# A change to a kernel

A Trainium2 kernel in Tile. Each change is traced through the code before it is run; then its result is given, and at the end why.

## The reference

~~~python
import numpy as np
def setup_inputs():
    N, E, D = 512, 65536, 1024
    return {
        "features": np.random.randn(N, D).astype(np.float32),
        "src": np.random.randint(0, N, size=(E,)).astype(np.int64),
        "dst": np.random.randint(0, N, size=(E,)).astype(np.int64),
        "w": np.random.randn(D, D).astype(np.float32),
    }
def reference(features, src, dst, w):
    N, D = features.shape
    src_feat = features[src]
    msg = src_feat @ w
    out = np.zeros((N, D), dtype=np.float32)
    np.add.at(out, dst, msg)
    return out.astype(np.float32)
import numpy as _np_drawn
_drawn = setup_inputs
def setup_inputs():
    _np_drawn.random.seed(125018694)
    return _drawn()
~~~

## The kernel

This version passes the check below.

~~~python
from contextlib import ExitStack
import concourse.bass as bass
import concourse.tile as tile
from concourse import bass_utils, mybir
from concourse._compat import with_exitstack
FP = mybir.dt.float32
FPH = mybir.dt.float16
BF = mybir.dt.bfloat16
I32 = mybir.dt.int32
U32 = mybir.dt.uint32
I16 = mybir.dt.int16
U8 = mybir.dt.uint8
F8 = mybir.dt.float8e5
ALU = mybir.AluOpType
ACTF = mybir.ActivationFunctionType
P = 128
N_NODES = 512
D = 1024
E = 65536
NCOLS = E // P
XCOLS = NCOLS + 2
CHUNKS = [64, 64, 112, 112, 104, 58]
FIRST = 2
CMAX = max(CHUNKS)
LANES = 8
WORD_BITS = (0x1F3 << 9) | 0x1DF
@with_exitstack
def kernel_body(
    ctx: ExitStack,
    tc: tile.TileContext,
    features: bass.AP,
    src: bass.AP,
    dst: bass.AP,
    w: bass.AP,
    out: bass.AP,
):
    nc = tc.nc
    N, Dm = features.shape
    E_ = src.shape[0]
    assert (N, Dm, E_) == (N_NODES, D, E), (N, Dm, E_)
    NS = N // P
    ND = Dm // P
    assert sum(CHUNKS) == XCOLS
    sb = ctx.enter_context(tc.tile_pool(name="mp_sb", bufs=1))
    psum = ctx.enter_context(tc.tile_pool(name="mp_psum", bufs=7, space=bass.MemoryType.PSUM))
    psum1 = ctx.enter_context(tc.tile_pool(name="mp_psum1", bufs=1, space=bass.MemoryType.PSUM))
    ring_ctx = tc.tile_pool(name="mp_ring", bufs=2)
    ring = ring_ctx.__enter__()
    ctx.enter_context(tc.manual_schedule())
    vec, act, pe, pool = nc.vector, nc.scalar, nc.tensor, nc.gpsimd
    src_raw = sb.tile([P, XCOLS, 2], I32, name="src_raw")
    dst_raw = sb.tile([P, XCOLS, 2], I32, name="dst_raw")
    src_v = src.rearrange("(p j) -> p j", p=P).bitcast(I32).rearrange("p (j t) -> p j t", t=2)
    dst_v = dst.rearrange("(p j) -> p j", p=P).bitcast(I32).rearrange("p (j t) -> p j t", t=2)
    starts = [sum(CHUNKS[:t]) for t in range(len(CHUNKS))]
    ca = starts[FIRST]
    nc.sync.dma_start(src_raw[:, 0:ca, :], src_v[:, 0:ca, :])
    nc.sync.dma_start(dst_raw[:, 0:ca, :], dst_v[:, 0:ca, :])
    ident = sb.tile([P, P], FPH, name="ident")
    pool.memset(ident[:], 1.0)
    pool.affine_select(ident[:], ident[:], pattern=[[-1, P]], compare_op=ALU.is_equal,
                       fill=0.0, base=0, channel_multiplier=1)
    f_sb = sb.tile([P, NS, D], FPH, name="f_sb")
    f_v = features.rearrange("(a i j) d -> i a j d", a=32, i=NS, j=4)
    for i in range(NS):
        pool.dma_start(f_sb[:, i, :], f_v[i])
    w_sb = sb.tile([P, ND, D], FPH, name="w_sb")
    w_v = w.rearrange("(m p) d -> p m d", p=P)
    pool.dma_start(w_sb[:, 0:4, 0:512], w_v[:, 0:4, 0:512])
    pool.dma_start(src_raw[:, ca:NCOLS, :], src_v[:, ca:, :])
    pool.dma_start(dst_raw[:, ca:NCOLS, :], dst_v[:, ca:, :])
    pool.dma_start(w_sb[:, 4:8, 0:512], w_v[:, 4:8, 0:512])
    pool.dma_start(w_sb[:, :, 512:D], w_v[:, :, 512:D])
    ones = sb.tile([P, ca], I32, name="ones")
    vec.memset(ones[:], 1)
    vec.memset(src_raw[:, NCOLS:XCOLS, :], -1)
    vec.memset(dst_raw[:, NCOLS:XCOLS, :], 0)
    u_t = sb.tile([P, XCOLS], I32, name="u_t")
    sh_t = sb.tile([P, XCOLS], I32, name="sh_t")
    e_t = sb.tile([P, XCOLS], I32, name="e_t")
    v_t = sb.tile([P, XCOLS], I32, name="v_t")
    vs_t = sb.tile([P, XCOLS], I32, name="vs_t")
    vd_t = sb.tile([P, ca], I32, name="vd_t")
    wi_t = sb.tile([P, XCOLS], I32, name="wi_t")
    dl_t = sb.tile([P, ca], I32, name="dl_t")
    kx_t = sb.tile([P, XCOLS, 4], I32, name="kx_t")
    lx_t = sb.tile([P, ca, 4], I32, name="lx_t")
    dk_t = sb.tile([P, XCOLS], I32, name="dk_t")
    z_t = sb.tile([P, CMAX, 4], I32, name="z_t")
    far_t = sb.tile([P, CMAX, LANES], FP, name="far_t")
    top = sb.tile([P, 1], FP, name="top")
    vec.memset(top[:], 158.0 * 8388608.0)
    bits_t = sb.tile([P, CMAX, LANES], I32, name="bits_t")
    pack_t = sb.tile([P, NCOLS], I32, name="pack_t")
    pair_t = sb.tile([P, NCOLS // 2], I32, name="pair_t")
    m_t = sb.tile([P, NCOLS // 2], I32, name="m_t")
    def codes(a, b):
        s, d = src_raw[:, a:b, 0], dst_raw[:, a:b, 0]
        vec.tensor_scalar(u_t[:, a:b], d, 1, 16, op0=ALU.logical_shift_right, op1=ALU.bitwise_and)
        vec.scalar_tensor_tensor(u_t[:, a:b], s, 12, u_t[:, a:b],
                                 op0=ALU.bitwise_and, op1=ALU.bitwise_or)
        act.activation(v_t[:, a:b], u_t[:, a:b], ACTF.Copy, bias=36.0, scale=3.0)
        vec.tensor_scalar(sh_t[:, a:b], s, 3, 3, op0=ALU.bitwise_and, op1=ALU.logical_shift_left)
        vec.tensor_scalar(e_t[:, a:b], d, 31 if b <= ca else 0x1DF, None, op0=ALU.bitwise_and)
    def values(a, b):
        if b <= ca:
            vec.tensor_tensor(vd_t[:, a:b], ones[:, a:b], e_t[:, a:b],
                              op=ALU.logical_shift_left)
        vec.tensor_tensor(vs_t[:, a:b], v_t[:, a:b], sh_t[:, a:b], op=ALU.logical_shift_left)
    def find_pairs(a, b):
        vec.scalar_tensor_tensor(pack_t[:, a:b], src_raw[:, a:b, 0], 9, dst_raw[:, a:b, 0],
                                 op0=ALU.logical_shift_left, op1=ALU.bitwise_or)
        act.activation(m_t[:, a // 2:b // 2], pack_t[:, a + 1:b:2], ACTF.Copy, bias=262144.0)
        pr = pair_t[:, a // 2:b // 2]
        vec.tensor_tensor(pr, pack_t[:, a:b:2], pack_t[:, a + 1:b:2], op=ALU.bitwise_xor)
        vec.tensor_scalar(pr, pr, WORD_BITS, None, op0=ALU.bitwise_and)
    def part_pairs(a, b):
        odd = vs_t[:, a + 1:b:2]
        vec.scalar_tensor_tensor(odd, pair_t[:, a // 2:b // 2], 0, odd,
                                 op0=ALU.not_equal, op1=ALU.mult)
    def take_out():
        mf = sb.tile([P, 1], FP, name="mf")
        mi = sb.tile([P, 1], I32, name="mi")
        vec.scalar_tensor_tensor(m_t[:], pair_t[:], 0, m_t[:], op0=ALU.is_equal, op1=ALU.mult,
                                 accum_out=mf[:])
        vec.tensor_copy(mi[:], mf[:])
        vec.tensor_scalar(src_raw[:, NCOLS:NCOLS + 1, 0], mi[:], 9, 512,
                          op0=ALU.logical_shift_right, op1=ALU.bitwise_xor)
        vec.tensor_scalar(dst_raw[:, NCOLS:NCOLS + 1, 0], mi[:], 511, None,
                          op0=ALU.bitwise_and)
    def lanes(to, key, x, k):
        act.activation(key, x, ACTF.Copy, bias=-(0.5 - 0.5 ** (k + 1)), scale=0.5 ** k)
        for l in range(0, LANES, 2):
            act.activation(to[:, :, l // 2], key, ACTF.Copy,
                           bias=-float(l + 65536 * (l + 1)), scale=65537.0)
    def s_lanes(a, b):
        lanes(kx_t[:, a:b], wi_t[:, a:b], src_raw[:, a:b, 0], 4)
    def d_lanes(a, b):
        lanes(lx_t[:, a:b], dl_t[:, a:b], dst_raw[:, a:b, 0], 6)
    def d_words(a, b):
        n = b - a
        act.activation(dk_t[:, a:b], e_t[:, a:b], ACTF.Copy, bias=-240.0)
        for l in range(0, LANES, 2):
            act.activation(z_t[:, :n, l // 2], dk_t[:, a:b], ACTF.Copy, scale=-65537.0,
                           bias=(64.0 * l + 31 - 240) * 65537 + 65536 * 65)
        act.activation(far_t[:, :n], z_t[:, :n].bitcast(I16), ACTF.Abs)
        act.activation(bits_t[:, :n], far_t[:, :n], ACTF.Relu, scale=-8388608.0, bias=top[:])
        xo = ring.tile([P, CMAX, LANES], I32, name="xo", tag="xo")
        act.activation(xo[:, :n].bitcast(U32), bits_t[:, :n].bitcast(FP), ACTF.Copy)
        return xo
    cpack_ps = psum1.tile([P, 256], FP, name="cpack_ps", padded_shape=[P, 512])
    def onehots(a, n, xo=None):
        b = a + n
        so = ring.tile([P, CMAX, 32], I32, name="so", tag="so")
        do = ring.tile([P, CMAX, 64], I32, name="do", tag="do")
        if xo is None:
            xo = ring.tile([P, CMAX, LANES], I32, name="xo", tag="xo")
            vec.scalar_tensor_tensor(
                xo[:, :n, :], lx_t[:, a:b].bitcast(I16), 0,
                vd_t[:, a:b].unsqueeze(2).broadcast_to([P, n, LANES]),
                op0=ALU.is_equal, op1=ALU.mult)
        kx = kx_t[:, a:b].bitcast(I16)
        vsb = vs_t[:, a:b].unsqueeze(2).broadcast_to([P, n, LANES])
        for p in range(32 // LANES):
            vec.scalar_tensor_tensor(
                so[:, :n, p * LANES:(p + 1) * LANES], kx, p * LANES, vsb,
                op0=ALU.is_equal, op1=ALU.mult)
        for k in range(8):
            o = do[:, :n, k * LANES:(k + 1) * LANES]
            if k <= 6:
                vec.tensor_scalar(o, xo[:, :n, :], 6 - k, 0x40404040,
                                  op0=ALU.logical_shift_left, op1=ALU.bitwise_and)
            else:
                vec.tensor_scalar(o, xo[:, :n, :], 1, 0x40404040,
                                  op0=ALU.logical_shift_right, op1=ALU.bitwise_and)
        return so, do
    def count(a, n, so, do):
        for c in range(0, n, 2):
            pe.matmul(
                cpack_ps[:],
                so[:, c:c + 2, :].bitcast(F8),
                do[:, c:c + 2, :].bitcast(F8),
                start=(a + c == 0),
                stop=(a + c == XCOLS - 2),
                perf_mode=mybir.MatmulPerfMode.DoubleRow,
                skip_group_check=True,
            )
    def idle(n):
        idle_ps = psum.tile([P, P], FP, name="idle_ps", tag="ps", padded_shape=[P, 512])
        for _ in range(n):
            pe.matmul(idle_ps[:], ident[:], ident[:], start=True, stop=True)
    ft_sb = sb.tile([P, ND, NS, P], FPH, name="ft_sb")
    fw_sb = sb.tile([P, NS, D], FPH, name="fw_sb")
    def transposes():
        for m2 in range(0, ND, 2):
            t_ps = psum.tile([P, 2, NS, P], FPH, name="t_ps", tag="ps")
            for m in range(2):
                for i in range(NS):
                    pe.transpose(t_ps[:, m, i, :], f_sb[:, i, (m2 + m) * P:(m2 + m + 1) * P],
                                 ident[:])
            act.copy(ft_sb[:, m2:m2 + 2], t_ps[:])
    def project(h, groups):
        ps = [psum.tile([P, 512], FP, name="p_ps", tag="ps") for _ in groups]
        for m in range(ND):
            for i, p_ps in zip(groups, ps):
                pe.matmul(p_ps[:], ft_sb[:, m, i, :], w_sb[:, m, h * 512:(h + 1) * 512],
                          start=(m == 0), stop=(m == ND - 1))
        for i, p_ps in zip(groups, ps):
            act.copy(fw_sb[:, i, h * 512:(h + 1) * 512], p_ps[:])
    c0 = CHUNKS[0]
    idle(72)
    codes(0, ca)
    s_lanes(0, c0)
    d_lanes(0, c0)
    find_pairs(0, ca)
    values(0, ca)
    part_pairs(0, ca)
    s_lanes(c0, ca)
    d_lanes(c0, ca)
    transposes()
    so, do = onehots(0, c0)
    count(0, c0, so, do)
    so, do = onehots(c0, ca - c0)
    spans = [(a, a + n) for a, n in zip(starts, CHUNKS)]
    s_lanes(*spans[2])
    find_pairs(ca, NCOLS)
    take_out()
    codes(ca, XCOLS)
    xos = {2: d_words(*spans[2])}
    s_lanes(*spans[3])
    values(ca, XCOLS)
    part_pairs(ca, NCOLS)
    project(0, range(NS))
    xos[3] = d_words(*spans[3])
    count(c0, ca - c0, so, do)
    for i in range(NS):
        if i == 2:
            s_lanes(*spans[4])
        project(1, [i])
    s_lanes(*spans[5])
    for t in range(FIRST, len(CHUNKS)):
        so, do = onehots(starts[t], CHUNKS[t], xos[t])
        if t + 2 < len(CHUNKS):
            xos[t + 2] = d_words(*spans[t + 2])
        count(starts[t], CHUNKS[t], so, do)
    idle(32)
    ring_ctx.__exit__(None, None, None)
    late = ctx.enter_context(tc.tile_pool(name="mp_late", bufs=1))
    cp_i = late.tile([P, 2, P], I32, name="cp_i")
    fld = late.tile([P, 4, NS, P], I32, name="fld")
    ct_sb = late.tile([P, 4, NS, P], FPH, name="ct_sb")
    accs = late.tile([P, 8], FP, name="accs")
    cp_v = cpack_ps.rearrange("p (b h lj) -> p h b lj", b=8, h=2)
    quarters = [(0, 0), (1, 0), (0, 1), (1, 1)]
    for q, (jd, lh) in enumerate(quarters):
        if jd == 0:
            vec.tensor_scalar(cp_i[:, lh].rearrange("p (b lj) -> p b lj", b=8), cp_v[:, lh],
                              32.0, None, op0=ALU.mult)
        for i in range(NS):
            vec.tensor_scalar(fld[:, q, i, :].rearrange("p (lj b) -> p lj b", b=8),
                              cp_i[:, lh].rearrange("p (b lj) -> p lj b", b=8),
                              3 * (i + 4 * jd), 7,
                              op0=ALU.logical_shift_right, op1=ALU.bitwise_and)
        act.activation(ct_sb[:, q], fld[:, q], ACTF.Copy, accum_out=accs[:, q:q + 1])
    mx_i = late.tile([P, 1], I32, name="mx_i")
    s1 = late.tile([P, 1], FP, name="s1")
    one_f = late.tile([P, 1], FP, name="one_f")
    lost = late.tile([1, 1], I32, name="lost")
    vec.memset(one_f[:], 1.0)
    vec.tensor_reduce(mx_i[:], cp_i[:], axis=mybir.AxisListType.XY, op=ALU.max)
    vec.tensor_scalar(accs[:, 4:5], mx_i[:], float(1 << 24), -4194304.0,
                      op0=ALU.is_ge, op1=ALU.mult)
    out_v = out.rearrange("(h l j r) d -> h j l r d", h=2, l=4, j=2)
    for q, (jd, lh) in enumerate(quarters):
        out_sb = late.tile([P, D], FP, name=f"out_sb{q}")
        for h in range(2):
            o_ps = psum.tile([P, 512], FP, name="o_ps", tag="ps")
            for i in range(NS):
                pe.matmul(o_ps[:], ct_sb[:, q, i, :], fw_sb[:, i, h * 512:(h + 1) * 512],
                          start=(i == 0), stop=(i == NS - 1))
            o = out_sb[:, h * 512:(h + 1) * 512]
            if h == 0:
                act.copy(o, o_ps[:])
            else:
                vec.tensor_copy(o, o_ps[:])
            nc.sync.dma_start(out_v[lh, jd][:, :, h * 512:(h + 1) * 512], o)
        if q == 0:
            vec.tensor_reduce(s1[:], accs[:, 0:5], axis=mybir.AxisListType.X, op=ALU.add)
        if q == 1:
            sum_ps = psum.tile([1, 1], FP, name="sum_ps", tag="ps", padded_shape=[P, 512])
            pe.matmul(sum_ps[:], s1[:], one_f[:], start=True, stop=True)
            vec.tensor_scalar(lost[:], sum_ps[:], float(E), None, op0=ALU.not_equal)
    flag = nc.values_load(lost[0:1, 0:1], min_val=0, max_val=1)
    with tc.If(flag > 0):
        general_path(tc, psum, features, w, out, src_raw, dst_raw)
def general_path(tc, psum, features, w, out, src_raw, dst_raw):
    nc = tc.nc
    vec, pe = nc.vector, nc.tensor
    NS, ND = N_NODES // P, D // P
    with tc.tile_pool(name="gp_sb", bufs=1) as gp:
        f32 = gp.tile([P, NS, D], FP, name="gp_f")
        nc.gpsimd.dma_start(f32[:], features.rearrange("(i p) d -> p i d", p=P))
        w32 = gp.tile([P, ND, D], FP, name="gp_w")
        nc.gpsimd.dma_start(w32[:], w.rearrange("(m p) d -> p m d", p=P))
        iota = gp.tile([P, N_NODES], FP, name="gp_iota")
        row = gp.tile([P, 1], FP, name="gp_row")
        vec.memset(iota[:], 1.0)
        vec.memset(row[:], -1.0)
        vec.tensor_tensor_scan(iota[:], iota[:], iota[:], row[:], op0=ALU.mult, op1=ALU.add)
        ks = gp.tile([P, NCOLS], FP, name="gp_ks")
        kd = gp.tile([P, NCOLS], FP, name="gp_kd")
        vec.tensor_copy(ks[:], src_raw[:, 0:NCOLS, 0])
        vec.tensor_copy(kd[:], dst_raw[:, 0:NCOLS, 0])
        zero = gp.tile([P, N_NODES], BF, name="gp_zero")
        vec.memset(zero[:], 0.0)
        c_ps = [psum.tile([P, N_NODES], FP, name=f"gp_c{i}", tag="ps") for i in range(NS)]
        for i in range(NS):
            pe.matmul(c_ps[i][:], zero[:, 0:P], zero[:], start=True, stop=False,
                      skip_group_check=True)
        so = gp.tile([P, N_NODES], BF, name="gp_so")
        do = gp.tile([P, N_NODES], BF, name="gp_do")
        with tc.For_i(0, NCOLS, 1) as c:
            vec.tensor_scalar(so[:], iota[:], ks[:, bass.ds(c, 1)], None, op0=ALU.is_equal)
            vec.tensor_scalar(do[:], iota[:], kd[:, bass.ds(c, 1)], None, op0=ALU.is_equal)
            for i in range(NS):
                pe.matmul(c_ps[i][:], so[:, i * P:(i + 1) * P], do[:], start=False, stop=False,
                          skip_group_check=True)
        for i in range(NS):
            pe.matmul(c_ps[i][:], zero[:, 0:P], zero[:], start=False, stop=True,
                      skip_group_check=True)
        c32 = gp.tile([P, NS, N_NODES], FP, name="gp_c32")
        for i in range(NS):
            vec.tensor_copy(c32[:, i, :], c_ps[i][:])
        at32 = gp.tile([P, ND, N_NODES], FP, name="gp_at")
        for m in range(ND):
            a_ps = psum.tile([P, N_NODES], FP, name="gp_aps", tag="ps")
            for i in range(NS):
                pe.matmul(a_ps[:], f32[:, i, m * P:(m + 1) * P], c32[:, i, :],
                          start=(i == 0), stop=(i == NS - 1))
            vec.tensor_copy(at32[:, m, :], a_ps[:])
        for q in range(NS):
            for h in range(2):
                o_ps = psum.tile([P, 512], FP, name="gp_ops", tag="ps")
                for m in range(ND):
                    pe.matmul(o_ps[:], at32[:, m, q * P:(q + 1) * P],
                              w32[:, m, h * 512:(h + 1) * 512],
                              start=(m == 0), stop=(m == ND - 1))
                o_sb = gp.tile([P, 512], FP, name="gp_o", bufs=2)
                vec.tensor_copy(o_sb[:], o_ps[:])
                nc.gpsimd.dma_start(out[q * P:(q + 1) * P, h * 512:(h + 1) * 512], o_sb[:])
_INS = ['features', 'src', 'dst', 'w']
_OUTS = [((512, 1024), 'float32')]
def kernel(**inputs):
    import numpy as _np
    import concourse.bacc as _bacc
    import concourse.tile as _tile
    from concourse import mybir as _mybir
    from concourse.bass_utils import run_bass_kernel_spmd as _run
    nc = _bacc.Bacc("TRN2", target_bir_lowering=False, num_devices=1)
    arrays, args = {}, []
    for name in _INS:
        a = _np.ascontiguousarray(inputs[name])
        if a.dtype.kind in "iu":
            a = a.astype(_np.int64)
        arrays[f"in_{name}_dram"] = a
        args.append(nc.dram_tensor(f"in_{name}_dram", a.shape, _mybir.dt.from_np(a.dtype), kind="ExternalInput").ap())
    for i, (shape, dtype) in enumerate(_OUTS):
        dt = _mybir.dt.from_np(_np.dtype(dtype))
        args.append(nc.dram_tensor(f"out_{i}_dram", shape, dt, kind="ExternalOutput").ap())
    with _tile.TileContext(nc) as tc:
        kernel_body(tc, *args)
    r = _run(nc, [arrays], core_ids=[0])
    got = tuple(r.results[0][f"out_{i}_dram"] for i in range(len(_OUTS)))
    return got[0]
~~~

## The check

Each version is built for the chip and then run in the instruction-level simulator with its race detector on. The run must end, and the outputs must be finite and agree with the reference within bounds. A version can fail by a data race, a semaphore race, a deadlock, NaN or inf, wrong values, a read of memory that it has not written, or a refusal by the build. The simulator fills memory that was never written with NaN and refuses most reads of bytes that still belong to an earlier tile. Tile gives a tile its slot at its first write; tiles of one tag take their slots in the order in which the code first writes them, while other ready work may be reordered; a deadlock over slots is found when the kernel is built. The race detector takes semaphore waits and drains, with what follows from them, as order. Queue order serves between TensorE's matmuls and transposes, except in the row-tile case below; on another engine it does not order a compute instruction's write after an earlier compute instruction's read, whatever the distance. It also counts as data races, when nothing orders them, two engines on one PSUM bank and 32-partition quadrant, reads included; two matmuls from different row tiles of one tiling mode into one bank and quadrant; and two Pool instructions in which different Q7 cores both read or both write the same 16 partitions, the cores being counted from each operand's start partition. A wait on an engine's compute instruction covers its earlier compute instructions. Most reads of SBUF or PSUM bytes last written under another tensor's name are refused, padding included.

## Change 1, to the kernel above

~~~diff
--- before.py
+++ after.py
@@ -19,7 +19,7 @@
 E = 65536
 NCOLS = E // P
 XCOLS = NCOLS + 2
-CHUNKS = [64, 64, 112, 112, 104, 58]
+CHUNKS = [40, 64, 112, 104, 88, 66, 40]
 FIRST = 2
 CMAX = max(CHUNKS)
 LANES = 8
@@ -60,6 +60,14 @@
     pool.memset(ident[:], 1.0)
     pool.affine_select(ident[:], ident[:], pattern=[[-1, P]], compare_op=ALU.is_equal,
                        fill=0.0, base=0, channel_multiplier=1)
+    ones = sb.tile([P, ca], I32, name="ones")
+    top = sb.tile([P, 1], FP, name="top")
+    blank = sb.tile([P, 512], FPH, name="blank")
+    pool.memset(ones[:], 1)
+    pool.memset(top[:], 158.0 * 8388608.0)
+    pool.memset(src_raw[:, NCOLS:XCOLS, :], -1)
+    pool.memset(dst_raw[:, NCOLS:XCOLS, :], 0)
+    vec.memset(blank[:], 0.0)
     f_sb = sb.tile([P, NS, D], FPH, name="f_sb")
     f_v = features.rearrange("(a i j) d -> i a j d", a=32, i=NS, j=4)
     for i in range(NS):
@@ -71,10 +79,6 @@
     pool.dma_start(dst_raw[:, ca:NCOLS, :], dst_v[:, ca:, :])
     pool.dma_start(w_sb[:, 4:8, 0:512], w_v[:, 4:8, 0:512])
     pool.dma_start(w_sb[:, :, 512:D], w_v[:, :, 512:D])
-    ones = sb.tile([P, ca], I32, name="ones")
-    vec.memset(ones[:], 1)
-    vec.memset(src_raw[:, NCOLS:XCOLS, :], -1)
-    vec.memset(dst_raw[:, NCOLS:XCOLS, :], 0)
     u_t = sb.tile([P, XCOLS], I32, name="u_t")
     sh_t = sb.tile([P, XCOLS], I32, name="sh_t")
     e_t = sb.tile([P, XCOLS], I32, name="e_t")
@@ -88,8 +92,6 @@
     dk_t = sb.tile([P, XCOLS], I32, name="dk_t")
     z_t = sb.tile([P, CMAX, 4], I32, name="z_t")
     far_t = sb.tile([P, CMAX, LANES], FP, name="far_t")
-    top = sb.tile([P, 1], FP, name="top")
-    vec.memset(top[:], 158.0 * 8388608.0)
     bits_t = sb.tile([P, CMAX, LANES], I32, name="bits_t")
     pack_t = sb.tile([P, NCOLS], I32, name="pack_t")
     pair_t = sb.tile([P, NCOLS // 2], I32, name="pair_t")
@@ -186,9 +188,9 @@
                 skip_group_check=True,
             )
     def idle(n):
-        idle_ps = psum.tile([P, P], FP, name="idle_ps", tag="ps", padded_shape=[P, 512])
+        idle_ps = psum.tile([P, 512], FP, name="idle_ps", tag="ps")
         for _ in range(n):
-            pe.matmul(idle_ps[:], ident[:], ident[:], start=True, stop=True)
+            pe.matmul(idle_ps[:], blank[:, 0:P], blank[:], start=True, stop=True)
     ft_sb = sb.tile([P, ND, NS, P], FPH, name="ft_sb")
     fw_sb = sb.tile([P, NS, D], FPH, name="fw_sb")
     def transposes():
@@ -208,10 +210,10 @@
         for i, p_ps in zip(groups, ps):
             act.copy(fw_sb[:, i, h * 512:(h + 1) * 512], p_ps[:])
     c0 = CHUNKS[0]
-    idle(72)
-    codes(0, ca)
+    idle(14)
     s_lanes(0, c0)
     d_lanes(0, c0)
+    codes(0, ca)
     find_pairs(0, ca)
     values(0, ca)
     part_pairs(0, ca)
@@ -237,13 +239,13 @@
         if i == 2:
             s_lanes(*spans[4])
         project(1, [i])
-    s_lanes(*spans[5])
+    s_lanes(spans[5][0], XCOLS)
     for t in range(FIRST, len(CHUNKS)):
         so, do = onehots(starts[t], CHUNKS[t], xos[t])
         if t + 2 < len(CHUNKS):
             xos[t + 2] = d_words(*spans[t + 2])
         count(starts[t], CHUNKS[t], so, do)
-    idle(32)
+    idle(5)
     ring_ctx.__exit__(None, None, None)
     late = ctx.enter_context(tc.tile_pool(name="mp_late", bufs=1))
     cp_i = late.tile([P, 2, P], I32, name="cp_i")
@@ -251,45 +253,74 @@
     ct_sb = late.tile([P, 4, NS, P], FPH, name="ct_sb")
     accs = late.tile([P, 8], FP, name="accs")
     cp_v = cpack_ps.rearrange("p (b h lj) -> p h b lj", b=8, h=2)
+    out_v = out.rearrange("(h l c r) d -> h c r l d", h=2, l=4, c=2)
     quarters = [(0, 0), (1, 0), (0, 1), (1, 1)]
-    for q, (jd, lh) in enumerate(quarters):
-        if jd == 0:
-            vec.tensor_scalar(cp_i[:, lh].rearrange("p (b lj) -> p b lj", b=8), cp_v[:, lh],
-                              32.0, None, op0=ALU.mult)
-        for i in range(NS):
-            vec.tensor_scalar(fld[:, q, i, :].rearrange("p (lj b) -> p lj b", b=8),
-                              cp_i[:, lh].rearrange("p (b lj) -> p lj b", b=8),
-                              3 * (i + 4 * jd), 7,
-                              op0=ALU.logical_shift_right, op1=ALU.bitwise_and)
-        act.activation(ct_sb[:, q], fld[:, q], ACTF.Copy, accum_out=accs[:, q:q + 1])
     mx_i = late.tile([P, 1], I32, name="mx_i")
     s1 = late.tile([P, 1], FP, name="s1")
     one_f = late.tile([P, 1], FP, name="one_f")
     lost = late.tile([1, 1], I32, name="lost")
+    junk = late.tile([P, NS * P], FPH, name="junk")
+    o_ps = {}
+    def convert(lh):
+        vec.tensor_scalar(cp_i[:, lh].rearrange("p (b lj) -> p b lj", b=8), cp_v[:, lh],
+                          32.0, None, op0=ALU.mult)
+    def fields(q):
+        jd, lh = quarters[q]
+        for i in range(NS):
+            vec.tensor_scalar(fld[:, q, i, :].rearrange("p (j b l) -> p j b l", j=4, b=8),
+                              cp_i[:, lh].rearrange("p (b l j) -> p j b l", b=8, l=4),
+                              3 * (i + 4 * jd), 7,
+                              op0=ALU.logical_shift_right, op1=ALU.bitwise_and)
+    def cast(q):
+        act.activation(ct_sb[:, q], fld[:, q], ACTF.Copy, accum_out=accs[:, q:q + 1])
+    def product(q, a, b):
+        o_ps[q, a] = psum.tile([P, b - a], FP, name="o_ps", tag="ps", padded_shape=[P, 512])
+        for i in range(NS):
+            pe.matmul(o_ps[q, a][:], ct_sb[:, q, i, :], fw_sb[:, i, a:b],
+                      start=(i == 0), stop=(i == NS - 1))
+    def deliver(eng, q, a, b, queue=nc.sync):
+        jd, lh = quarters[q]
+        o = late.tile([P, b - a], FP, name=f"o{q}_{a}")
+        (act.copy if eng is act else vec.tensor_copy)(o[:], o_ps[q, a][:])
+        queue.dma_start(out_v[lh, jd][:, :, a:b], o[:])
     vec.memset(one_f[:], 1.0)
+    convert(0)
+    fields(0)
+    for i in range(NS):
+        act.copy(ct_sb[:, 0, i, :], fld[:, 0, i, :])
+    product(0, 0, 512)
+    product(0, 512, D)
+    fields(1)
+    cast(1)
+    act.activation(junk[:], ct_sb[:, 0], ACTF.Copy, accum_out=accs[:, 0:1])
+    product(1, 0, 512)
+    product(1, 512, D)
+    deliver(vec, 0, 0, 512)
+    deliver(act, 0, 512, D)
+    convert(1)
+    fields(2)
+    cast(2)
+    product(2, 0, 512)
+    product(2, 512, D)
+    deliver(vec, 1, 0, 512)
+    deliver(act, 1, 512, D)
+    fields(3)
+    cast(3)
     vec.tensor_reduce(mx_i[:], cp_i[:], axis=mybir.AxisListType.XY, op=ALU.max)
     vec.tensor_scalar(accs[:, 4:5], mx_i[:], float(1 << 24), -4194304.0,
                       op0=ALU.is_ge, op1=ALU.mult)
-    out_v = out.rearrange("(h l j r) d -> h j l r d", h=2, l=4, j=2)
-    for q, (jd, lh) in enumerate(quarters):
-        out_sb = late.tile([P, D], FP, name=f"out_sb{q}")
-        for h in range(2):
-            o_ps = psum.tile([P, 512], FP, name="o_ps", tag="ps")
-            for i in range(NS):
-                pe.matmul(o_ps[:], ct_sb[:, q, i, :], fw_sb[:, i, h * 512:(h + 1) * 512],
-                          start=(i == 0), stop=(i == NS - 1))
-            o = out_sb[:, h * 512:(h + 1) * 512]
-            if h == 0:
-                act.copy(o, o_ps[:])
-            else:
-                vec.tensor_copy(o, o_ps[:])
-            nc.sync.dma_start(out_v[lh, jd][:, :, h * 512:(h + 1) * 512], o)
-        if q == 0:
-            vec.tensor_reduce(s1[:], accs[:, 0:5], axis=mybir.AxisListType.X, op=ALU.add)
-        if q == 1:
-            sum_ps = psum.tile([1, 1], FP, name="sum_ps", tag="ps", padded_shape=[P, 512])
-            pe.matmul(sum_ps[:], s1[:], one_f[:], start=True, stop=True)
-            vec.tensor_scalar(lost[:], sum_ps[:], float(E), None, op0=ALU.not_equal)
+    deliver(vec, 2, 0, 512)
+    vec.tensor_reduce(s1[:], accs[:, 0:5], axis=mybir.AxisListType.X, op=ALU.add)
+    product(3, 0, 512)
+    sum_ps = psum.tile([1, 1], FP, name="sum_ps", tag="ps", padded_shape=[P, 512])
+    pe.matmul(sum_ps[:], s1[:], one_f[:], start=True, stop=True)
+    product(3, 512, 768)
+    product(3, 768, D)
+    deliver(act, 2, 512, D)
+    vec.tensor_scalar(lost[:], sum_ps[:], float(E), None, op0=ALU.not_equal)
+    deliver(vec, 3, 0, 512)
+    deliver(act, 3, 512, 768, act)
+    deliver(vec, 3, 768, D)
     flag = nc.values_load(lost[0:1, 0:1], min_val=0, max_val=1)
     with tc.If(flag > 0):
         general_path(tc, psum, features, w, out, src_raw, dst_raw)
@@ -331,23 +362,28 @@
         c32 = gp.tile([P, NS, N_NODES], FP, name="gp_c32")
         for i in range(NS):
             vec.tensor_copy(c32[:, i, :], c_ps[i][:])
-        at32 = gp.tile([P, ND, N_NODES], FP, name="gp_at")
-        for m in range(ND):
+        at32 = gp.tile([P, ND * N_NODES], FP, name="gp_at")
+        with tc.For_i(0, ND, 1) as m:
             a_ps = psum.tile([P, N_NODES], FP, name="gp_aps", tag="ps")
+            fm = gp.tile([P, NS, P], FP, name="gp_fm")
+            vec.tensor_copy(fm[:], f32[:, :, bass.ds(m * P, P)])
             for i in range(NS):
-                pe.matmul(a_ps[:], f32[:, i, m * P:(m + 1) * P], c32[:, i, :],
+                pe.matmul(a_ps[:], fm[:, i, :], c32[:, i, :],
                           start=(i == 0), stop=(i == NS - 1))
-            vec.tensor_copy(at32[:, m, :], a_ps[:])
-        for q in range(NS):
+            vec.tensor_copy(at32[:, bass.ds(m * N_NODES, N_NODES)], a_ps[:])
+        at_v = at32.rearrange("p (m n) -> p m n", m=ND)
+        with tc.For_i(0, N_NODES, P) as r:
+            ar = gp.tile([P, ND, P], FP, name="gp_ar")
+            vec.tensor_copy(ar[:], at_v[:, :, bass.ds(r, P)])
             for h in range(2):
                 o_ps = psum.tile([P, 512], FP, name="gp_ops", tag="ps")
                 for m in range(ND):
-                    pe.matmul(o_ps[:], at32[:, m, q * P:(q + 1) * P],
+                    pe.matmul(o_ps[:], ar[:, m, :],
                               w32[:, m, h * 512:(h + 1) * 512],
                               start=(m == 0), stop=(m == ND - 1))
-                o_sb = gp.tile([P, 512], FP, name="gp_o", bufs=2)
+                o_sb = gp.tile([P, 512], FP, name="gp_o")
                 vec.tensor_copy(o_sb[:], o_ps[:])
-                nc.gpsimd.dma_start(out[q * P:(q + 1) * P, h * 512:(h + 1) * 512], o_sb[:])
+                nc.gpsimd.dma_start(out[bass.ds(r, P), h * 512:(h + 1) * 512], o_sb[:])
 _INS = ['features', 'src', 'dst', 'w']
 _OUTS = [((512, 1024), 'float32')]
 def kernel(**inputs):
~~~

### Trace

1. The hunks in order.
- `CHUNKS`: seven chunks, sum 514; `ca` 128→104, `c0` 40, `CMAX` stays 112; starts 0, 40, 104, 216, 320, 408, 474.
- Memsets of `ones`, `top` and the pad columns move from VectorE to Pool; new `blank` [128,512] fp16, zeroed on VectorE.
- `idle`: [128,512] fp32 tile, tag "ps", operands `blank`.
- `idle(14)`; `codes(0, ca)` after the first lanes.
- `s_lanes(spans[5][0], XCOLS)`; `idle(5)`.
- Tail: new `out_v`, new `fld` column order, `junk`, per-piece `o` tiles, one DMA from ScalarE's queue.
- `general_path`: two `For_i` loops, `gp_fm`, `gp_ar`, flat `at32`, `gp_o` without `bufs=2`.

2. Are the chunks fully covered? All starts and sizes are even, so the DoubleRow pairs `c:c + 2` and the `a // 2` slices hold. `s_lanes` covers 0–40, 40–104, spans 2, 3, 4, then 408–514, which is spans 5 and 6. The loop runs t=2..6 and builds `xos[4]`, `xos[5]`, `xos[6]` at t=2, 3, 4. Tag "xo" has two slots: the first write of xo[t+2] needs xo[t] released, and its readers in `onehots(t)` are written just before. At t=6, a=474, c=38 gives 512 = `XCOLS - 2`, so stop fires once. `ones`, `vd_t`, `dl_t`, `lx_t` are read only below 104.

3. Do the Pool memsets race? Every operand starts at partition 0 and spans 128, so core k keeps partitions 16k..16k+15 in each instruction. The Trainium skill, "GPSIMD Engine Reference", warns only of a core reading what a different core wrote. The pad columns 512:514 are disjoint from the DMA ranges 0:104 and 104:512. `take_out` overwrites column 512 from VectorE, a write after write on a tracked tile, for which Tile emits the wait. Immediates 1, -1, 0 into int32 and an fp32 value into `top` are plain SBUF writes.

4. `idle`: `blank` is written whole before TensorE reads it. lhsT [128,128], rhs [128,512], output 512 fp32 = 2 KiB, one bank. The tile has no reader, and its slot frees after the last matmul. `codes` has no dependence on the lanes: `s_lanes` and `d_lanes` read only the raw tiles.

5. Node map of `cpack_ps`. The word index of `do` is k·8 + lane, the byte is b', and column = 32k + 4·lane + b'. `vd = 1 << (d & 31)`. The mask 0x40 keeps bit 6 of each byte; with shift 6−k, byte b' is set when e = 8b' + k. So k = d&7, b' = (d>>3)&3, lane = d>>6. `cp_v` "(b h lj)" gives b = d&7, h = lane>>2 = d bit 8, lj = 4·(lane&3) + j, with l = d bits 6–7 and j = d bits 3–4. `u_t` takes d bit 5 through `(d>>1)&16`, which is the field half `jd`. Hence d = 256h + 64l + 32jd + 8j + b.

6. Does the new store agree with that map? `cp_i[:, lh]` is stored (b, l, j); the input view "p (b l j) -> p j b l" is right, with j=4. The output view stores `fld` column m = 32j + 4b + l. `ct_sb[:, q, i, :]` is lhsT, so m becomes the output partition. `out_v` = "(h l c r) d" with r=32 gives row = 256h + 64l + 32c + r, ordered [h, c, r, l, d]. Partition m pairs with r = m>>2 = 8j + b and l = m&3. Row = 256·lh + 64l + 32jd + 8j + b, equal to d in step 5.

7. Are those access patterns legal? The `tensor_scalar` now has three free dims: input steps (1, 16, 4) with counts (4, 8, 4), output contiguous. The Trainium skill, "SBUF — State Buffer", gives operands a 4-D layout with partitions from dim 0 only, and every step here stays inside the row. The DMA destination is [32,4,n] against a [128,n] source, last dim contiguous; the element counts match and each row is named once. ScalarE's queue may issue a plain fp32 copy.

8. Is every tail read preceded by a write? `accs[:, 0]` comes from the `junk` activation over all of `ct_sb[:, 0]`, which four `act.copy` calls wrote; counts ≤7 are exact in fp16, so the sum equals the earlier one. `junk` is [128,512] and the input [128,4,128], 512 elements each; whether the builder demands equal shapes is not printed. `accs[:, 1:4]` come from `cast(1..3)` and `accs[:, 4]` from `mx_i`, all ahead of the `s1` reduce over 0:5. `convert(1)` precedes `fields(2)`, `fields(3)` and the max over `cp_i[:]`. `junk` lands on bytes freed by the ring and is only written.

9. Slots of "ps", seven. Order of first writes: idle(5), (0,0), (0,512), (1,0), (1,512), (2,0), (2,512), (3,0), sum, (3,512), (3,768). At (2,0) quarter 0 is already delivered in code. At (3,0) the live tiles are (2,512) and itself. The peak at (3,768) is (2,512), (3,0), sum, (3,512), (3,768): five. Each tile pads to one bank, so the VectorE and ScalarE evacuations of (3,512) and (3,768) use different banks. Each group starts with `start=(i == 0)` in its own bank. `cpack_ps` is read by VectorE alone.

10. Can the queues form a cycle? VectorE's `deliver(vec, 0, 0, 512)` waits on TensorE (0,0), which waits on ScalarE's copies, which wait on `fields(0)`, earlier on VectorE. The sum matmul waits on `s1`, which waits on `cast(3)` and follows `deliver(vec, 2, 0, 512)`, whose product precedes it on TensorE. Every wait points backward in code order.

11. Space. The `o` tiles total 16 KiB, as `out_sb` did; `blank` and `junk` add 2 KiB; the `ca`-sized tiles shrink by 24 columns; `gp_fm` 2 KiB and `gp_ar` 4 KiB are added, and `gp_o` drops 2 KiB. Growth is small.

12. `general_path` is built even when `flag` is 0. `bass.ds(m * P, P)` and `bass.ds(m * N_NODES, N_NODES)` are register offsets on VectorE SBUF operands, and `out[bass.ds(r, P), ...]` is one on a Pool DMA. Matmul operands stay static through `fm` and `ar`. For m=7: columns 896:1024 and 3584:4096, in bounds; for r=384: rows 384:512. `gp_o` has one slot: the h=1 tile waits for the h=0 DMA, which needs nothing later. PSUM tiles are now allocated inside dynamic loops from the outer pool, each written and read within one trip, with the `c_ps` tiles released before. The Trainium skill does not say how such allocation is built. Values match the old loops if the path runs.

13. Weighing. No step shows a fault on the printed lines. The riskiest new access is the store through `out_v[lh, jd][:, :, a:b]`, closed by the view "p (j b l) -> p j b l" in `fields`, which step 6 matched to the node map. What remains is a build refusal in the loop-allocated tiles of step 12 or the `junk` shape of step 8, neither shown by a line. The version is expected to pass.

Verdict before the run: it passes the check (chance of passing: 77 in 100).

### Result

The version passed the check. It also gave the right result on a Trainium2 chip.

## Why change 1 passed

A near version read memory that it had not written, or went out of bounds:

~~~text
RuntimeError: Attempt to read data for sbuf tensor kx_t_103 (id: 22) accessed memory that's uninitialized
~~~

From that version to this one:

~~~diff
--- before.py
+++ after.py
@@ -240,5 +240,5 @@
             s_lanes(*spans[4])
         project(1, [i])
-    s_lanes(*spans[5])
+    s_lanes(spans[5][0], XCOLS)
     for t in range(FIRST, len(CHUNKS)):
         so, do = onehots(starts[t], CHUNKS[t], xos[t])
@@ -376,12 +376,13 @@
             ar = gp.tile([P, ND, P], FP, name="gp_ar")
             vec.tensor_copy(ar[:], at_v[:, :, bass.ds(r, P)])
-            with tc.For_i(0, D, 512) as h:
+            for h in range(2):
                 o_ps = psum.tile([P, 512], FP, name="gp_ops", tag="ps")
                 for m in range(ND):
-                    pe.matmul(o_ps[:], ar[:, m, :], w32[:, m, bass.ds(h, 512)],
+                    pe.matmul(o_ps[:], ar[:, m, :],
+                              w32[:, m, h * 512:(h + 1) * 512],
                               start=(m == 0), stop=(m == ND - 1))
                 o_sb = gp.tile([P, 512], FP, name="gp_o")
                 vec.tensor_copy(o_sb[:], o_ps[:])
-                nc.gpsimd.dma_start(out[bass.ds(r, P), bass.ds(h, 512)], o_sb[:])
+                nc.gpsimd.dma_start(out[bass.ds(r, P), h * 512:(h + 1) * 512], o_sb[:])
 _INS = ['features', 'src', 'dst', 'w']
 _OUTS = [((512, 1024), 'float32')]
~~~

The change turns six chunks into seven, and the `s_lanes` calls that fill `kx_t` are written out by hand. In the earlier kernel `spans[5]` was the last chunk, 456–514, so `s_lanes(*spans[5])` ended at `XCOLS` and that protected the reads. With the new `CHUNKS`, `spans[5]` is 408–474 and a seventh span, 474–514, follows it. The loop `for t in range(FIRST, len(CHUNKS))` extends to t=6 by itself, and `onehots(474, 40, xos[6])` reads `kx = kx_t[:, a:b].bitcast(I16)` over columns 474–514.

`s_lanes(spans[5][0], XCOLS)` keeps this right: it writes 408–514 in one call, so 0–40, 40–104, 104–216, 216–320, 320–408 and 408–514 cover all 514 columns.

The near version kept `s_lanes(*spans[5])`. No line wrote the last 40 columns of `kx_t`, and the simulator refused a read of `kx_t_103` as uninitialized. The message names the tile but not the reader; it is likely the first `scalar_tensor_tensor` into `so` at t=6, since `onehots` holds the only reads of `kx_t`.

The rule comes from the message and the check: for most reads, every column read must first be written under that tile's name. The coverage itself is counted from the code. The chip run of the passing version is given as right; no chip run of the near version is shown.

The trace in hindsight. Step 2 decided it, counting `s_lanes` through 408–514; step 13 ranked the `out_v` store above this risk.

Step 4 is false in "`s_lanes` and `d_lanes` read only the raw tiles": `lanes` also reads `key`, that is `wi_t` or `dl_t`, after writing it. Moving `codes` remains safe, since it touches neither.

The pass settles both build doubts: the `junk` shape (step 8) and PSUM tiles allocated inside `For_i` (step 12) were accepted. The right results bear out the node map of steps 5 and 6, provided `flag` was 0, since `general_path` would overwrite `out`; the value of `flag` is not printed. Step 8's "bytes freed by the ring" was a guess about placement. No message shows whether `general_path` executed, so step 12's claim on its values is not shown by a run.

To carry over. When a chunk list gains an entry, list every hand-written per-span producer call beside the loop that consumes the spans. Check that the written column ranges reach the last column the loop reads.
